# A change to a kernel

A Trainium2 kernel in raw Bass. Each change is traced through the code before it is run; then its result is given, and at the end why.

## The inputs

From the reference program:

~~~python
D_MODEL = 1024
BATCH = 1
SEQ = 256
DEPTH = 1
HEAD_DIM = 64
A_HEADS = 8
DIL_PATTERNS = ((128, 1), (512, 4), (2048, 16))
DIL_BLOCK = 128
B_HEADS = 8
B_KV_HEADS = 2
B_GROUP = B_HEADS // B_KV_HEADS
CMP_LEN = 32
CMP_STRIDE = 16
CMP_HIDDEN = 128
SEL_BLOCK = 64
SEL_TOPN = 16
SEL_Q_CHUNK = 64
CMP_OVERLAP = (1.0, 2.0, 2.0, 2.0, 1.0)
WIN_LEN = 512
WIN_BLOCK = 128
N_BRANCH = 3
REL_BUCKETS = 32
REL_MAX_DIST = 2048
N_HEADS_TOTAL = A_HEADS + B_HEADS
FFN_HIDDEN = ((-(-8 * D_MODEL // 3)) + 255) // 256 * 256
RMS_EPS = 1e-6
A_WIDTH = A_HEADS * HEAD_DIM
B_WIDTH = B_HEADS * HEAD_DIM
KV_WIDTH = B_KV_HEADS * HEAD_DIM
GATE_WIDTH = B_HEADS * N_BRANCH
IN_SPLITS = (A_WIDTH, A_WIDTH, A_WIDTH, B_WIDTH, KV_WIDTH, KV_WIDTH, KV_WIDTH, KV_WIDTH, KV_WIDTH, KV_WIDTH, GATE_WIDTH)
IN_WIDTH = sum(IN_SPLITS)
SCALE = HEAD_DIM ** -0.5
DEPTH_2 = 2
GRID_W = 64
CTX_LEN = 256
ATT_HEADS = 8
ATT_HEAD_DIM = 64
ATT_QK_DIM = ATT_HEADS * 2 * ATT_HEAD_DIM
Q_BLOCK = 128
def setup_inputs(seed=0):
    out = dict(first_inputs(seed))
    for name, value in second_inputs(seed + 1).items():
        if name != "x":
            out[name + "_2"] = value
    return out
def setup_inputs(seed=0):
    import zlib
    import numpy as np
    out = dict(_drawn_inputs(seed))
    spreads = {}
    factors = {'norm1_g': 6.628,
     'rel_bias': 3.438,
     'cmp_k_b1': 8.0,
     'cmp_v_b1': 8.0,
     'norm2_g': 3.781,
     'norm_f_g': 2.703,
     'norm_mix_g_2': 3.022,
     'conv_b_2': 8.0,
     'ssd_d_2': 8.0,
     'ssd_norm_g_2': 5.019,
     'lambda_q1_2': 3.237,
     'lambda_k1_2': 8.0,
     'lambda_q2_2': 6.235,
     'lambda_k2_2': 7.09,
     'attn_subln_g_2': 6.591}
    for name, (base, spread) in spreads.items():
        noise = np.random.default_rng([zlib.crc32(name.encode()), seed]).standard_normal(out[name].shape)
        drawn = base * np.exp(spread * noise) if base else spread * noise
        out[name] = jnp.asarray(drawn.astype(out[name].dtype))
    for name, factor in factors.items():
        out[name] = (out[name] * factor).astype(out[name].dtype)
    return out
~~~

## The kernel

This version passes the check below. Parts that the changes do not touch are left out, as marked.

~~~python
import math
from contextlib import ExitStack
import numpy as np
import concourse.bass as bass
from concourse import mybir
S = 256
T = 512
D = 1024
P = 128
KC = D // P
HD = 64
NEG = -1.0e30
EPS = 1e-6
FFN1 = 2816
FC1 = FFN1 // P
FFC = 4 * D // P
NG = 8
DI = 2048
QKV = 1024
SSD_Z = 3 * QKV
SSD_X = SSD_Z + DI
SSD_B = SSD_X + DI
SSD_C = SSD_B + 1024
SSD_DT = SSD_C + 1024
GATE_A = SSD_DT + 64
GATE_S = GATE_A + D
SLOTS = 10
LINE = 383
C_ID, C_UP, C_LO, C_ONE, C_PERM = 0, 128, 256, 384, 512
C_COS, C_SIN, C_CMP, C_SEL = 640, 896, 1152, 1182
C_END = 1184
PARAM_ROWS = {
# ... lines 33 to 38 left out
PARAM_SIZE = [116, 96, 96, 96, 96, 96]
PHASES = ["setup", "bias", "norm1", "A", "B", "wout1", "norm2", "ffn1", "down1", "normf1"]
# ... lines 41 to 43 left out
NORMS = ["norm1", "norm2", "normf1", "mixnorm0", "mlpnorm0", "mixnorm1", "mlpnorm1", "normend"]
ADA = {"ffn1": (0, 0, 8), "down1": (0, 8, 4), "f10": (1, 0, 8), "f20": (1, 8, 4)}
FWD = [2, 3, 0, 1]
BWD = [3, 2, 1, 0]
FRONT = ("x0", "x1", "B", "C", "z0", "z1")
YORDER = ([2, 3, 0, 1], [0, 1])
def state_parts(l):
    parts = []
    for i, ch in enumerate(YORDER[l]):
        for d, order in enumerate((FWD, BWD)):
            if order.index(ch):
                parts.append((i, d, order.index(ch)))
    return parts
def t5_buckets(dist):
    large = 16 + (np.log(np.maximum(dist, 1).astype(np.float32) / np.float32(16))
                  / math.log(2048 / 16) * 16).astype(np.int32)
    return np.where(dist < 16, dist, np.minimum(large, 31))
def constants():
# ... lines 62 to 86 left out
    lines = np.concatenate([np.tile(dilated, (8, 1)), np.tile(causal, (8, 1))]).astype(np.float32)
    return {"const": c, "onehot": hot, "lines": lines}
def span(at, n):
    return slice(at, at + n)
def chunked(w):
    return w.rearrange("(c p) n -> p c n", p=P)
# ... lines 93 to 97 left out
    def col(key, w, at, n=P, k0=0, k1=KC):
        tiles.append((key, [((0, k1 - k0, 0, n), w[:, k0:k1, at:at + n])]))
    def two(key, w, at0, at1):
        tiles.append((key, [((0, KC, 0, 64), w[:, :, at0:at0 + 64]), ((0, KC, 64, 64), w[:, :, at1:at1 + 64])]))
    def ada(l, u):
        w = chunked(a["ada_w_2"][l])
        for j in range(4):
            tiles.append((("ada", l, u, j), [(None, w[:, 2 * j:2 * j + 2, 512 * u:512 * u + 512])]))
# ... lines 106 to 165 left out
def softmax_units_a():
    units = []
    for h in range(2):
        for qt in range(2):
            units.append(dict(part=64 * h, q=qt * P, k0=0, nk=P * (qt + 1), head=h, qt=qt,
                              out=(64 * h, qt * P), first=True, last=True))
    return units
def softmax_units_b():
    units = []
    for r in range(4):
        for qt in range(2):
            for br in range(3):
                units.append(dict(part=64 * (r % 2), q=qt * P, k0=0, nk=15 if br == 0 else P * (qt + 1), head=r, qt=qt,
                                  branch=br, out=(64 * (r % 2), (r // 2) * S + qt * P), first=br == 0, last=br == 2))
    return units
def units_diff(layer):
    return [(h, qt, 0 if qt < 2 else S, T if qt < 2 else S) for h in range(8) for qt in range(2 if layer else 4)]
def build(nc, a, out):
    fp32 = mybir.dt.float32
    ALU = mybir.AluOpType
    ACT = mybir.ActivationFunctionType
    AX = mybir.AxisListType
# ... lines 188 to 194 left out
    cs_dram = nc.dram_tensor("cs_rows", [64, T], fp32, kind="Internal")
    line_dram = nc.dram_tensor("bias_lines", [16, LINE], fp32, kind="Internal")
    ctx = ExitStack()
    with ctx:
        def sb(name, shape):
            return ctx.enter_context(nc.sbuf_tensor(name, shape, fp32))
        def sem(name):
            return ctx.enter_context(nc.semaphore(name))
        hT = sb("hT", [P, KC, T])
        xnT = sb("xnT", [P, KC, T])
        W = sb("W", [P, SLOTS, KC, P])
        BIG = sb("BIG", [P, 16384])
        TMP = sb("TMP", [P, 13000])
# ... lines 208 to 216 left out
        PSA = ctx.enter_context(nc.psum_tensor("ps", [P, 8, 512], fp32))
        PS = [PSA[:, b, :] for b in range(8)]
# ... lines 219 to 222 left out
        SBANK = [0, 1, 7]
        DEPTH = len(SBANK)
# ... lines 225 to 248 left out
        yz, attT, mT = carve(BIG, (16, T), (KC, T), (KC, T))
        csb, ec, zs = carve(BIG[:, 8192:], (4, 2, 4, P), (4, 4, P), (2, 2, T))
        hid2, = carve(BIG, (FFC, T))
        (tabs, ssq, xs, xc, xcd, cbm, btm, mt, H, ysq) = carve(
            TMP, (4, 4, 64), (T,), (4, T), (2, 4, S), (2, 2, S), (2, 4, P), (T,), (4, 4, P), (2, 3, S), (2, T))
        dtw = carve(BIG[:, 4096:], (T,), (T,), (T,), (T,), (T,), (T,), (4, HD), (T,))
# ... lines 255 to 270 left out
            {k: sem(f"{k}_{x}") for k in ("A", "B", "att")}
            for x in ("scores", "max", "exp", "prob", "probT", "probTs", "value", "kept_out"))
        rnd = {k: sem(f"{k}_round") for k in ("A", "B")}
        kept = {k: sem(f"{k}_kept") for k in ("A", "B", "att")}
# ... lines 275 to 285 left out
        names = ("center", "conv", "xs", "gated", "tr", "btm", "xc", "xcd", "cbm", "states", "h", "skip",
                 "below", "mexp", "mready", "eexp", "ec", "ychunk", "y1", "ysq", "acc")
        ssd = {(l, x): sem(f"ssd{l}_{x}") for l in range(2) for x in names}
        csb_in = [sem(f"cs_broadcast{ch}") for ch in range(4)]
        out_t, out_e, out_d = sem("out_transposed"), sem("out_copied"), sem("out_stored")
        tiles_of = {"wout1": 8, "ffn1": 2 * FC1, "down1": 8}
# ... lines 292 to 299 left out
        def begin(eng, ph):
            if phase_no[ph]:
                eng.wait_ge(phase_done, 3 * phase_no[ph])
        def end(eng):
            eng.drain()
            eng.sem_inc(phase_done, 1)
        def made(eng, key):
            n = number[key]
            eng.wait_ge(slot_used[n % SLOTS], n // SLOTS + 1)
        def flat(v):
            return v.rearrange("p a b -> p (a b)")
        def wide_slot(s):
            return flat(W[:, s, :, :]).rearrange("p (k n) -> p k n", n=512)
        def wide(l):
            return S if l else T
        def segments(n):
            return [(0, 0, S)] + ([(1, S, T)] if n == T else [])
        def tap(l, g, t, k):
            return prmT[:, 2 + 2 * l + k // 3, span(32 * (k % 3) + (2 * g, 2 * g + 1, g + 16, g + 24)[t], 1)]
        block = ctx.enter_context(nc.Block())
        @block.sync
# ... lines 321 to 337 left out
        def _(pool):
# ... lines 339 to 341 left out
            def row(name, src):
                g, r = PARAM_ROWS[name]
                n = src.shape[0]
                pool.dma_start(rows[r:r + n, g, :], src).then_inc(in_rows, 16)
            def vec(v):
                return v.rearrange("(r p) -> r p", p=P)
# ... lines 348 to 374 left out
            for k, x in enumerate(("q1", "k1", "q2", "k2")):
                pool.dma_start(lamv[:, k, :], a[f"lambda_{x}_2"].rearrange("(o l) d -> o (l d)", o=1)
                               .to_broadcast([P, P])).then_inc(in_small, 16)
            begin(pool, "bias")
            pool.dma_start(onehot[0:32, :], a["onehot"]).then_inc(in_w, 16)
            pool.dma_start(lines_c, a["lines"]).then_inc(in_w, 16)
# ... lines 381 to 391 left out
            for l in range(2):
                pool.wait_ge(dt_dve, 9 * l + 7)
                pool.dma_start(cs_dram[:, :], dtw[7][0:64, :]).then_inc(cs_out, 16)
                pool.wait_ge(cs_out, 16 * (l + 1))
                order = YORDER[l]
                n_ch = len(order)
                parts = state_parts(l)
                R = lambda x, n: pool.wait_ge(ssd[l, x], n)
                def broadcast(g, i):
                    ch = order[i]
                    if g:
                        R("mexp", 2 * (n_ch * (g - 1) + i) + 2)
                        R("eexp", len(parts) * (g - 1) + max(k for k, part in enumerate(parts) if part[0] == i) + 1)
                    for d in range(2):
                        pool.dma_start(csb[:, ch, d, :, :], bass.AP(
                            tensor=cs_dram, offset=(g * 4 + 32 * d) * T + ch * P, ap=[[0, P], [T, 4], [1, P]]))\
                            .then_inc(csb_in[ch], 16)
                for i in range(n_ch):
                    broadcast(0, i)
                for g in range(NG):
                    for i, ch in enumerate(order):
                        for k, (place, d, _) in enumerate(parts):
                            if place == i:
# ... lines 415 to 431 left out
        def _(act):
            A = nc.scalar.activation
            def copy(dst, src):
                return A(dst, src, ACT.Copy)
            def squares(name, n):
                k = NORMS.index(name)
                begin(act, name)
                for c in range(KC):
                    A(xnT[:, c, 0:n], hT[:, c, 0:n], ACT.Square).then_inc(n_sq, 1)
                act.wait_ge(n_ms, k + 1)
                A(rb[:, 0:n], rb[:, 0:n], ACT.Sqrt).then_inc(n_rt, 1)
            def shifted(name, l, which, n):
                squares(name, n)
                k = NORMS.index(name)
                for c in range(KC):
                    act.wait_ge(n_x, 8 * k + c + 1)
                    for m, lo, hi in segments(n):
                        A(xnT[:, c, lo:hi], xnT[:, c, lo:hi], ACT.Identity, bias=modc[:, l, 24 * which + c, m:m + 1])
                end(act)
            def soft(name, i, n_units, u, w, pbuf, ptbuf, src, scale, colt):
                base = i * n_units
                act.wait_ge(u_mx[name], base + (w + 1))
                A(pbuf[:, w % DEPTH, 0:u["nk"]], src, ACT.Exp, bias=colt[:, w % DEPTH, 0:1], scale=scale,
                  accum_out=colt[:, w % DEPTH, 1:2]).then_inc(u_ex[name], 1)
            def soft_t(name, i, n_units, u, w, ptbuf):
                act.wait_ge(u_tp[name], i * n_units + (w + 1))
                nk = u["nk"]
                if nk < P:
                    copy(ptbuf[0:nk, w % DEPTH, 0:P], PS[2][0:nk, 0:P]).then_inc(u_pt[name], 1)
                else:
                    copy(ptbuf[:, w % DEPTH, 0:nk], PS[2][:, 0:nk]).then_inc(u_pt[name], 1)
            def soft_all(name, i, src_of, scale, pbuf, ptbuf, colt):
                us = units[name]
                ahead = DEPTH - 1
                for w in range(len(us) + ahead):
                    if w < len(us):
                        soft(name, i, len(us), us[w], w, pbuf, ptbuf, src_of(us[w], w), scale, colt)
                    if w >= ahead:
                        soft_t(name, i, len(us), us[w - ahead], w - ahead, ptbuf)
# ... lines 471 to 481 left out
            act.wait_ge(in_small, 16 * 13)
            A(small[0:64, 2:4], small[0:64, 2:4], ACT.Exp)
            act.wait_ge(set_s, 1)
            A(small[:, 12:16], small[:, 8:12], ACT.Exp).then_inc(set_s, 1)
            end(act)
            begin(act, "bias")
            end(act)
            squares("norm1", S)
# ... lines 490 to 498 left out
                act.sem_inc(rnd["A"], 1)
            end(act)
            begin(act, "B")
            for g in range(2):
# ... lines 503 to 509 left out
                for n, prm in enumerate(("kb1", "vb1")):
                    col = PARAM_ROWS[prm][1]
                    act.wait_ge(cmp_s, g * 4 + (n + 1))
                    A(hidc[:, n, :], PS[3 * n][:, 0:15], ACT.Gelu_apprx_tanh,
                      bias=prmT[:, 0, col:col + 1]).then_inc(cmp_e, 1)
                act.wait_ge(cmp_s, g * 4 + 4)
                copy(kcmp[:, :], PS[1][:, 0:15]).then_inc(cmp_e, 1)
# ... lines 517 to 536 left out
            for l in range(2):
# ... lines 538 to 542 left out
                xb, ax, e, den, z, w2, tot, csr = dtw
                order = YORDER[l]
                n_ch = len(order)
                parts = state_parts(l)
                R = lambda x, n: act.wait_ge(ssd[l, x], n)
                def wide_of(t):
                    return T if t < 3 else n_tok
                def center(g, t):
                    made(act, ("ssd", l, g, FRONT[t]))
                    if g:
                        R("tr", 3 * g)
                        if t < 2:
                            R("skip", 2 * (g - 1) + t + 1)
                        if t == 3:
                            R("ec", len(parts) * g)
                    n = wide_of(t)
                    A(xs[:, t, 0:n], PS[t % 2][:, 0:n], ACT.Copy, scale=tap(l, g, t, 2)).then_inc(ssd[l, "center"], 1)
                def activated(g, t):
                    R("conv", 4 * g + t + 1)
                    n = wide_of(t)
                    A(xs[:, t, 0:n], xs[:, t, 0:n], ACT.Silu, bias=tap(l, g, t, 5)).then_inc(ssd[l, "xs"], 1)
                def gated(g, t):
                    made(act, ("ssd", l, g, f"z{t}"))
                    if g >= 2:
                        R("y1", 2 * (g - 2) + 2)
                    A(zs[:, g % 2, t, 0:n_tok], PS[t][:, 0:n_tok], ACT.Silu).then_inc(ssd[l, "gated"], 1)
                def decays(g, i):
                    ch = order[i]
                    act.wait_ge(csb_in[ch], 32 * (8 * l * (ch < 2) + g + 1))
                    c = n_ch * g + i
                    if c >= 2:
                        R("ychunk", c - 1)
                    for d in range(2):
                        for h in range(4):
                            last = A(mt[:, (2 * c + d) % 4, h, :], csb[:, ch, d, h, :], ACT.Relu, scale=-1.0,
                                     bias=tabs[:, 2, ch, span(g * 4 + 32 * d + h, 1)])
                        last.then_inc(ssd[l, "below"], 1)
                    for d in range(2):
                        R("below", 2 * c + d + 1)
                        m = mt[:, (2 * c + d) % 4, :, :]
                        A(m, m, ACT.Exp, scale=-1.0).then_inc(ssd[l, "mexp"], 1)
                    for k, (place, d, _) in enumerate(parts):
                        if place == i:
                            n = len(parts) * g + k
                            if n >= 4:
                                R("ychunk", n_ch * ((n - 4) // len(parts)) + parts[(n - 4) % len(parts)][0] + 1)
                            A(ec[:, n % 4, :, :], csb[:, ch, d, :, :], ACT.Exp).then_inc(ssd[l, "eexp"], 1)
                def finish(g):
                    for t in range(2):
                        R("y1", 2 * g + t + 1)
                        if g:
                            R("acc", 2 * g - 1)
                        y = yz[:, 2 * g + t, 0:n_tok]
                        A(ysq[:, t, 0:n_tok], y, ACT.Square).then_inc(ssd[l, "ysq"], 1)
                        A(y, y, ACT.Copy, scale=prmT[:, 0, span(64 + 16 * l + 2 * g + t, 1)])
                act.wait_ge(dt_dve, 9 * l + 1)
                A(e[0:64, :], ax[0:64, :], ACT.Exp, scale=-1.0).then_inc(dt_act, 1)
                center(0, 0)
                center(0, 1)
                act.wait_ge(dt_pe, 6 * l + 2)
                copy(flat(tabs[:, 0, :, :]), PS[5][:, 0:256]).then_inc(dt_act, 1)
                act.wait_ge(dt_pe, 6 * l + 3)
                copy(flat(tot), PS[6][:, 0:256]).then_inc(dt_act, 1)
                center(0, 2)
                act.wait_ge(dt_pe, 6 * l + 6)
                A(flat(tabs[:, 3, :, :]), PS[3][:, 0:256], ACT.Exp).then_inc(dt_act, 1)
                act.wait_ge(dt_dve, 9 * l + 8)
                act.drain()
                A(tabs[:, 1, :, :], tabs[:, 1, :, :], ACT.Exp).then_inc(dt_act, 1)
                center(0, 3)
                for t in range(4):
                    activated(0, t)
                for t in range(2):
                    gated(0, t)
                for g in range(NG):
                    more = g < NG - 1
                    R("tr", 3 * g + 1)
                    if g:
                        R("states", 3 * g)
                    copy(btm[:, :], PS[6][:, :]).then_inc(ssd[l, "btm"], 1)
                    decays(g, 0)
                    decays(g, 1)
                    R("xs", 4 * g + 2)
                    for t in range(2):
                        A(yz[:, 2 * g + t, 0:n_tok], xs[:, t, 0:n_tok], ACT.Copy,
                          scale=dcol[:, l, span(2 * g + t, 1)]).then_inc(ssd[l, "skip"], 1)
                    if more:
                        center(g + 1, 0)
                        center(g + 1, 1)
                    if l == 0:
                        decays(g, 2)
                    if more:
                        center(g + 1, 2)
                    if l == 0:
                        decays(g, 3)
                    if more:
                        center(g + 1, 3)
                        for t in range(4):
                            activated(g + 1, t)
                        for t in range(2):
                            gated(g + 1, t)
                    finish(g)
                end(act)
                name = f"att{l}"
                nq = n_tok // P
                us = units[name]
                begin(act, name)
                act.wait_ge(ssd_ms, l + 1)
                A(ssq[:, 0:n_tok], ssq[:, 0:n_tok], ACT.Sqrt).then_inc(ssd_rt, 1)
                def keep(h, t):
                    made(act, ("att", l, h, t))
                    if t == "q":
                        A(qk[:, h % 2, 0, 0:n_tok], PS[4][:, 0:n_tok], ACT.Copy, scale=HD ** -0.5).then_inc(kept["att"], 1)
                    elif t == "k":
                        copy(qk[:, h % 2, 1, :], PS[5][:, :]).then_inc(kept["att"], 1)
                    else:
                        if h >= 2:
                            act.wait_ge(u_pv["att"], 32 * l + (h - 1) * nq)
                        copy(flat(va[:, h % 2, :, :]), PS[4][:, :]).then_inc(kept["att"], 1)
                def prob_t(s):
                    nk = us[s][3]
                    act.wait_ge(u_tp["att"], 32 * l + s + 1)
                    if s >= 2:
                        act.wait_ge(u_pv["att"], 32 * l + s - 1)
                    copy(PTa[:, s % 2, 0:nk], PS[6][:, 0:nk]).then_inc(u_pt["att"], 1)
                def squares_of(s):
                    h, qt = us[s][0:2]
                    act.wait_ge(u_out["att"], 32 * l + s + 1)
                    if s:
                        act.wait_ge(o_sq, 32 * l + s)
                    A(junk[:, :], otm[:, qt, h, :], ACT.Square, accum_out=oss[:, qt, h:h + 1]).then_inc(o_sq, 1)
                for t in "qkv":
                    keep(0, t)
                for s, (h, qt, k0, nk) in enumerate(us):
# ... lines 677 to 680 left out
                    for c in range(2):
                        A(Pa[:, s % 2, c, 0:nk], PS[b + c][:, 0:nk], ACT.Exp, bias=cola[:, s % 4, c:c + 1],
                          accum_out=cola[:, s % 4, 2 + c:3 + c]).then_inc(u_ex["att"], 1)
                    if h < 7 and l == 1 and qt == 1:
# ... lines 685 to 713 left out
                for i in range(8):
                    b = g_before[f"f1{l}"]
                    for n in range(4):
                        made(act, (f"f1{l}", i, n))
                        act.wait_ge(g_free, i * 4 + (b + n + 1))
                        A(fr[:, n, 0:n_tok], PS[4 + n][:, 0:n_tok], ACT.Relu).then_inc(g_mid, 1)
                end(act)
                begin(act, f"f2{l}")
# ... lines 722 to 732 left out
        def _(pe):
            mm = nc.tensor.matmul
            def tile(key):
                n = number[key]
                pe.wait_ge(slot_full[n % SLOTS], full_at[n])
                return W[:, n % SLOTS, :, :]
            def give(last, key):
                last.then_inc(slot_used[number[key] % SLOTS], 1)
            def product(keys, dst, rhs, m=P, chunks=KC):
                k, total = 0, chunks
                for key in keys:
                    w = tile(key)
                    for c in range(min(KC, total - k)):
                        last = mm(dst, w[:, c, 0:m], rhs(k), start=k == 0, stop=k == total - 1)
                        k += 1
                    give(last, key)
                return last
            def token_major(key, dst, tiles, width):
                w = tile(key)
                for t in range(tiles):
                    for c in range(KC):
                        last = mm(dst(t), xnT[:, c, t * P:(t + 1) * P], w[:, c, 0:width],
                                  start=c == 0, stop=c == KC - 1)
                give(last, key)
                return last
            def ada_rows(l, u):
                n = 12 * l + u
                if n >= 2:
                    pe.wait_ge(ada_kept, n - 1)
                for j in range(4):
                    tile(("ada", l, u, j))
                    w = wide_slot(number["ada", l, u, j] % SLOTS)
                    for k in range(2):
                        c = 2 * j + k
                        g = 32 * (c % 4)
                        last = mm(PS[n % 2][g:g + 32, :], cact[:, c, :], w[:, k, :], start=c < 4, stop=c >= 4)
                    give(last, ("ada", l, u, j))
            def ada_columns(l, u):
                n = 12 * l + u
                pe.wait_ge(ada_kept, n + 1)
                if n >= 2:
                    pe.wait_ge(ada_added, n - 1)
                for t in range(4):
                    last = mm(PS[2][:, 8 * (n % 2) + 2 * t:8 * (n % 2) + 2 * t + 2], arow[:, n % 2, t * P:(t + 1) * P],
                              cst[:, C_SEL:C_SEL + 2], start=True, stop=True)
                last.then_inc(ada_cols, 1)
            def ada(ph, i):
                if ph in ADA:
                    l, first, n = ADA[ph]
                    if 0 < i <= n:
                        ada_columns(l, first + i - 1)
                    if i < n:
                        ada_rows(l, first + i)
            def norm(name, n):
                k = NORMS.index(name)
                begin(pe, name)
                for c in range(KC):
                    pe.wait_ge(n_sq, 8 * k + c + 1)
                    last = mm(PS[0][:, 0:n], ones, xnT[:, c, 0:n], start=c == 0, stop=c == KC - 1)
                last.then_inc(n_sum, 1)
                end(pe)
            def scores(name, i, u, w, qa, ka):
                n = len(units[name])
                if w >= DEPTH:
                    pe.wait_ge(u_ex[name], i * n + (w - DEPTH + 1))
                lo = u["part"]
                mm(PS[SBANK[w % DEPTH]][:, 0:u["nk"]], qa, ka, start=True, stop=True).then_inc(u_sc[name], 1)
            def values(name, i, u, w, pbuf, ptbuf, v, obank):
# ... lines 801 to 804 left out
                for kb in range(kbs):
                    r = min(nk, P)
                    last = nc.tensor.transpose(PS[2][0:r, kb * P:(kb + 1) * P], pbuf[:, w % DEPTH, kb * P:kb * P + r], ident)
                last.then_inc(u_tp[name], 1)
                pe.wait_ge(u_pt[name], i * n + (w + 1))
                part, col = u["out"]
                for kb in range(kbs):
                    r = min(nk, P)
                    last = mm(PS[obank][part:part + v(kb).shape[1], col:col + P], v(kb), ptbuf[0:r, w % DEPTH, kb * P:(kb + 1) * P],
                              start=u["first"] and kb == 0, stop=u["last"] and kb == kbs - 1)
                last.then_inc(u_pv[name], 1)
            def soft_all(name, i, qk_of, v_of, pbuf, ptbuf, obank, between={}):
                us = units[name]
                ahead = DEPTH - 1
                for w in range(ahead):
                    scores(name, i, us[w], w, *qk_of(us[w]))
                for w, u in enumerate(us):
                    if w + ahead < len(us):
                        scores(name, i, us[w + ahead], w + ahead, *qk_of(us[w + ahead]))
                    if w in between:
                        between[w]()
                    values(name, i, u, w, pbuf, ptbuf, v_of(u), obank)
# ... lines 827 to 842 left out
            end(pe)
            begin(pe, "bias")
            pe.wait_ge(in_w, 16 * 8)
            mm(PS[0][0:16, 0:LINE], small[0:32, 32:48], onehot[0:32, :], start=True, stop=True).then_inc(line_ps, 1)
# ... lines 847 to 850 left out
            def a_front(i):
                return [lambda: product([("A", i, 0)], PS[4][:, 0:S], x1), lambda: product([("A", i, 1)], PS[5][:, 0:S], x1),
                        lambda: token_major(("A", i, 2), lambda t: PS[6][:, t * P:(t + 1) * P], 2, P)]
            def a_back(i, more):
                pe.wait_ge(rnd["A"], i * 3 + 3)
                pe.wait_ge(kept["A"], i * 3 + 3)
                soft_all("A", i, lambda u: (q1[u["part"]:u["part"] + 64, 0, u["q"]:u["q"] + P],
                                            k1[u["part"]:u["part"] + 64, 0:u["nk"]]),
                         lambda u: (lambda kb: v1[:, kb, u["part"]:u["part"] + 64]), Pb, PT, 3,
                         dict(zip((0, 1, 2), a_front(i + 1))) if more else {})
                pe.drain()
                pe.sem_inc(rnd["A"], 1)
# ... lines 863 to 892 left out
                def operands(u):
                    q = q1[u["part"]:u["part"] + 64, u["head"] // 2, u["q"]:u["q"] + P]
                    return q, [kcmp, k1, k2][u["branch"]][u["part"]:u["part"] + 64, 0:u["nk"]]
                def vals(u):
                    br = u["branch"]
                    return (lambda kb: vcmp[0:15, :]) if br == 0 else (
                        lambda kb: v1[:, kb, 64 * (br - 1):64 * br])
# ... lines 900 to 903 left out
            def dense(ph, times, keys_of, dst, rhs, chunks=KC):
                begin(pe, ph)
                b = g_before[ph]
                n = len(keys_of(0))
                for i in range(times):
                    for t, keys in enumerate(keys_of(i)):
                        pe.wait_ge(g_free, i * n + (b + t + 5 - n))
                        product(keys, dst(t), rhs, chunks=chunks)
                    ada(ph, i)
                if ph in ADA and ADA[ph][2] == times:
                    ada(ph, times)
                end(pe)
            def single(ph):
                return lambda i: [[(ph, i, t)] for t in range(4)]
# ... lines 918 to 923 left out
            for l in range(2):
# ... lines 925 to 931 left out
                begin(pe, ph)
                order = YORDER[l]
                n_ch = len(order)
                parts = state_parts(l)
                R = lambda x, n: pe.wait_ge(ssd[l, x], n)
                def front(g, t):
                    if t >= 2:
                        R("conv", 4 * g + t - 1)
                    elif g:
                        R("gated", 2 * (g - 1) + t + 1)
                    n = T if t < 3 else nt
                    product([("ssd", l, g, FRONT[t])], PS[t % 2][:, 0:n], lambda k: xnT[:, k, 0:n])
                def turned(g):
# ... lines 945 to 949 left out
                    last.then_inc(ssd[l, "tr"], 1)
                    for ch in range(n_ch):
                        last = mm(PS[7][:, ch * P:(ch + 1) * P], xs[:, 2, ch * P:(ch + 1) * P],
                                  xs[:, 3, ch * P:(ch + 1) * P], start=True, stop=True)
# ... lines 954 to 975 left out
                def outputs(g, i):
                    ch = order[i]
                    R("mready", 2 * (n_ch * g + i) + 2)
                    here = [(k, d, n) for k, (place, d, n) in enumerate(parts) if place == i]
# ... lines 980 to 985 left out
                    for pair in range(2):
# ... lines 987 to 993 left out
                        for n, term in enumerate(terms):
                            for half, (lhs, rhs) in enumerate(term):
                                last = mm(PS[2 + pair][64 * half:64 * half + 64, ch * P:(ch + 1) * P], lhs, rhs,
                                          start=n == 0, stop=n == len(terms) - 1)
                    last.then_inc(ssd[l, "ychunk"], 1)
                xb, ax, e, den, z, w2, tot, csr = dtw
                product([("dt", l)], PS[4][0:64, :], xa, 64)
# ... lines 1001 to 1093 left out
                def scores(s):
                    h, qt, k0, nk = us[s]
                    if qt == 0:
                        pe.wait_ge(roped, 8 * l + h + 1)
                    if s >= 2:
                        pe.wait_ge(u_ex["att"], 64 * l + 2 * (s - 1))
                    for c in range(2):
                        last = mm(PS[2 * (s % 2) + c][:, 0:nk], qk[64 * c:64 * c + 64, h % 2, 0, qt * P:(qt + 1) * P],
                                  qk[64 * c:64 * c + 64, h % 2, 1, k0:k0 + nk], start=True, stop=True)
                    last.then_inc(u_sc["att"], 1)
                def turn(s):
                    nk = us[s][3]
                    pe.wait_ge(u_pn["att"], 32 * l + s + 1)
                    if s:
                        pe.wait_ge(u_pt["att"], 32 * l + s)
                    for kb in range(nk // P):
                        last = nc.tensor.transpose(PS[6][:, kb * P:(kb + 1) * P], Pa[:, s % 2, 0, kb * P:(kb + 1) * P], ident)
                    last.then_inc(u_tp["att"], 1)
                def values(s):
                    h, qt, k0, nk = us[s]
                    pe.wait_ge(u_pt["att"], 32 * l + s + 1)
                    if qt == 0:
                        pe.wait_ge(kept["att"], 24 * l + 3 * h + 3)
                    if s:
                        pe.wait_ge(u_out["att"], 32 * l + s)
                    for kb in range(nk // P):
                        last = mm(PS[7][:, qt * P:(qt + 1) * P], PTa[:, s % 2, kb * P:(kb + 1) * P],
                                  va[:, h % 2, k0 // P + kb, :], start=kb == 0, stop=kb == nk // P - 1)
                    last.then_inc(u_pv["att"], 1)
# ... lines 1123 to 1143 left out
                def gates(i):
                    for n, t in enumerate(("ga", "gs")):
                        if i >= 2:
                            pe.wait_ge(m_sig, 16 * l + 2 * (i - 2) + n + 1)
                        else:
                            pe.wait_ge(kept["att"], 24 * l + 24)
                            pe.wait_ge(rot_read, 8 * l + 8)
                            if i == 1:
                                pe.wait_ge(u_pt["att"], 32 * l + len(us))
                                pe.wait_ge(u_out["att"], 32 * l + len(us))
                        product([("merge", l, i, t)], PS[4 + 2 * (i % 2) + n][:, 0:nt], xn)
                def normed(qt):
                    pe.wait_ge(o_nm, 4 * l + qt + 1)
                    for half in range(2):
                        if qt >= 2:
                            pe.wait_ge(o_kept, 8 * l + 2 * (qt - 2) + half + 1)
                        for h in range(4):
                            last = nc.tensor.transpose(PS[2 * (qt % 2) + half][:, h * P:(h + 1) * P],
                                                       otm[:, qt, 4 * half + h, :], ident)
                        last.then_inc(o_tr, 1)
                def merged(i):
                    if i >= 2:
                        pe.wait_ge(m_done, 8 * l + i - 1)
                    else:
                        pe.wait_ge(o_kept, 8 * l + 2 * nq)
                    product([("merge", l, i, "ao")], PS[2 * (i % 2)][:, 0:nt], lambda k: attT[:, k, 0:nt])
                    product([("merge", l, i, "so0"), ("merge", l, i, "so1")], PS[2 * (i % 2) + 1][:, 0:nt],
                            lambda k: yz[:, k, 0:nt], chunks=16)
# ... lines 1172 to 1197 left out
        def _(dve):
            V = nc.vector
            def prm(name, n=1, k=0):
                g, r = PARAM_ROWS[name]
                return prmT[:, g, r + k:r + k + n]
# ... lines 1203 to 1276 left out
            dve.wait_ge(set_s, 2)
            V.tensor_tensor(small[:, 16:18], small[:, 14:16], small[:, 12:14], ALU.subtract)
            dve.wait_ge(set_e, 15)
            dve.drain()
            for l in range(2):
                init = 0.8 - 0.6 * math.exp(-0.3 * l)
                V.tensor_scalar(small[:, 20 + l:21 + l], small[:, 16 + l:17 + l], init, None, ALU.subtract)
                V.tensor_scalar(small[:, 24 + l:25 + l], prm(f"subln{l}"), 1.0 - init, None, ALU.mult)
            end(dve)
            begin(dve, "bias")
            dve.wait_ge(line_ps, 1)
            dve.wait_ge(in_w, 16 * 8)
# ... lines 1289 to 1293 left out
            def bias_table(head, u):
                return biasT[:, head, S - u["nk"]:S]
            begin(dve, "A")
            for i in range(4):
                dve.wait_ge(rnd["A"], i * 3 + 3)
                V.tensor_scalar(biasraw[:, 0:2, :], biasT[:, span(i * 2, 2), :], 1.0, None, ALU.mult)
                soft_all("A", i, Pb, cols, lambda u: biasraw[:, u["head"], S - u["nk"]:S], lambda u: None)
                dve.wait_ge(u_pv["A"], i * 4 + 4)
                V.tensor_scalar(mix1[:, span(i, 1), :], PS[3][:, 0:S].unsqueeze(1), 1.0, None, ALU.mult)
                dve.drain()
                dve.sem_inc(rnd["A"], 1)
            end(dve)
            begin(dve, "B")
            for g in range(2):
                dve.wait_ge(rnd["B"], g * 3 + 3)
                V.tensor_scalar(biasraw[:, 0:4, :], biasT[:, span(g * 4 + 8, 4), :], 1.0, None, ALU.mult)
                made(dve, ("B", g, 6))
                raw = PS[7][:, 0:S].rearrange("p (n l) -> p l n", l=16)
# ... lines 1312 to 1315 left out
                dve.wait_ge(kept["B"], g * 6 + 1)
                V.tensor_scalar(gsel[:, :, :], gate1[:, :, span(g * 12, 12)], 1.0, None, ALU.mult)
                dve.drain()
                soft_all("B", g, Pb, cols,
# ... lines 1320 to 1322 left out
                dve.wait_ge(u_pv["B"], g * 24 + 24)
                V.tensor_scalar(mix1[:, span(g * 2 + 4, 2), :], PS[3][:, :].rearrange("p (c t) -> p c t", c=2),
                                1.0, None, ALU.mult)
                dve.drain()
                dve.sem_inc(rnd["B"], 1)
            end(dve)
            def last_key(ph, i, n, t):
                return (ph, i, {"down1": 3 * t + 2, "f20": 4 * t + 3, "f21": 4 * t + 3}.get(ph, t))
            def residual(ph, times, n, n_tok, gate, l=0):
                begin(dve, ph)
                for i in range(times):
                    for t in range(n):
                        made(dve, last_key(ph, i, n, t))
                        for m, lo, hi in segments(n_tok):
                            h = hT[:, span(i * n + t, 1), lo:hi]
                            ps = PS[4 + t][:, lo:hi].unsqueeze(1)
                            if gate is None:
                                last = V.tensor_tensor(h, ps, h, ALU.add)
                            else:
                                last = V.scalar_tensor_tensor(out=h, in0=ps, scalar=modc[:, l, span(i * n + (gate + t), 1), m:m + 1]
                                                              .rearrange("p a b -> p (a b)"),
                                                              in1=h, op0=ALU.mult, op1=ALU.add)
# ... lines 1345 to 1351 left out
            for i in range(FC1 // 2):
                for n in range(2):
                    made(dve, ("ffn1", i, 2 * n + 1))
                    dve.wait_ge(g_mid, i * 2 + (n + 1))
                    V.tensor_tensor(hid1[:, span(i * 2 + n, 1), :], ffs[:, n, :].unsqueeze(1),
                                    PS[5 + 2 * n][:, 0:S].unsqueeze(1), ALU.mult).then_inc(g_free, 2)
                ada("ffn1", i)
# ... lines 1359 to 1362 left out
            for l in range(2):
# ... lines 1364 to 1403 left out
                V.tensor_scalar(r(ax), r(xb), small[0:64, 2 + l:3 + l], -1.0, ALU.mult, ALU.mult).then_inc(dt_dve, 1)
                order = YORDER[l]
                n_ch = len(order)
                R = lambda x, n: dve.wait_ge(ssd[l, x], n)
                def conv(g, t):
                    R("center", 4 * g + t + 1)
                    n = T if t < 3 else nt
                    acc = xs[:, t, 0:n].rearrange("p (s n) -> p s n", n=S)
                    raw = PS[t % 2][:, 0:n].rearrange("p (s n) -> p s n", n=S)
                    for k in (0, 1, 3, 4):
                        lo, hi = max(0, 2 - k), S - max(0, k - 2)
                        last = V.scalar_tensor_tensor(out=acc[:, :, lo:hi], in0=raw[:, :, lo + k - 2:hi + k - 2],
                                                      scalar=tap(l, g, t, k), in1=acc[:, :, lo:hi],
                                                      op0=ALU.mult, op1=ALU.add)
                        if k < 4:
                            dve.drain()
                    last.then_inc(ssd[l, "conv"], 1)
                def per_head(table, ch, d, g):
                    return tabs[:, table, ch, span(g * 4 + 32 * d, 4)].unsqueeze(2).to_broadcast([P, 4, HD])
                def decayed(g, step):
                    for d, chunks in enumerate((FWD, BWD)):
                        ch = chunks[step]
                        last = V.tensor_tensor(xcd[:, d, step % 2, :].rearrange("p (h e) -> p h e", e=HD),
                                               PS[4 + ch // 2][:, (ch % 2) * S:(ch % 2) * S + S]
                                               .rearrange("p (h e) -> p h e", e=HD), per_head(1, ch, d, g), ALU.mult)
                    last.then_inc(ssd[l, "xcd"], 1)
                def carried(g, step):
                    R("states", 3 * g + step + 1)
                    ps = PS[6 + step % 2][:, :].rearrange("p (d c) -> p d c", d=2)
                    if step == 0:
                        V.tensor_copy(H[:, :, 0, :], ps).then_inc(ssd[l, "h"], 1)
                        return
                    for d, chunks in enumerate((FWD, BWD)):
                        V.tensor_tensor(H[:, d, step, :].rearrange("p (h e) -> p h e", e=HD),
                                        H[:, d, step - 1, :].rearrange("p (h e) -> p h e", e=HD),
                                        per_head(3, chunks[step], d, g), ALU.mult)
                    dve.drain()
                    V.tensor_tensor(H[:, :, step, :], H[:, :, step, :], ps, ALU.add).then_inc(ssd[l, "h"], 1)
                def masked(g, i):
                    for d in range(2):
                        c = 2 * (n_ch * g + i) + d
                        R("mexp", c + 1)
                        V.tensor_tensor(mt[:, c % 4, :, :], mt[:, c % 4, :, :],
                                        cbm[:, d, order[i], :].unsqueeze(1).to_broadcast([P, 4, P]), ALU.mult)\
                            .then_inc(ssd[l, "mready"], 1)
                conv(0, 0)
                conv(0, 1)
                dve.wait_ge(dt_pe, 6 * l + 4)
                V.tensor_copy(r(csr), PS[7][0:64, :]).then_inc(dt_dve, 4)
                dve.wait_ge(dt_pe, 6 * l + 5)
                V.tensor_copy(tabs[:, 2, :, :], PS[2][:, 0:256].rearrange("p (c h) -> p c h", c=4))
                dve.wait_ge(dt_act, 5 * l + 4)
                dve.drain()
                V.tensor_tensor(tabs[:, 1, :, :], PS[3][:, 0:256].rearrange("p (c h) -> p c h", c=4), tabs[:, 2, :, :],
                                ALU.subtract).then_inc(dt_dve, 1)
                dve.wait_ge(dt_act, 5 * l + 5)
                V.tensor_tensor(tabs[:, 1, :, :], tabs[:, 1, :, :], tabs[:, 0, :, :], ALU.mult).then_inc(dt_dve, 1)
                conv(0, 2)
                conv(0, 3)
                for g in range(NG):
                    more = g < NG - 1
                    R("tr", 3 * g + 2)
                    dve.drain()
                    cb = PS[7][:, 0:nt].rearrange("p (c t) -> p c t", t=P)
                    for d, tri in enumerate((upper, lower)):
                        last = V.tensor_tensor(cbm[:, d, 0:n_ch, :], cb, tri.unsqueeze(1).to_broadcast([P, n_ch, P]), ALU.mult)
                    last.then_inc(ssd[l, "cbm"], 1)
                    R("tr", 3 * g + 3)
                    if g:
                        R("states", 3 * g)
                    decayed(g, 0)
                    decayed(g, 1)
                    if g:
                        R("ychunk", n_ch * g)
                    for d in range(2):
                        for b in range(n_ch // 2):
                            last = V.tensor_tensor(
                                xc[:, d, 2 * b:2 * b + 2, :].rearrange("p c (h e) -> p c h e", e=HD),
                                PS[4 + b][:, :].rearrange("p (c h e) -> p c h e", c=2, e=HD),
                                tabs[:, 0, 2 * b:2 * b + 2, span(g * 4 + 32 * d, 4)].unsqueeze(3)
                                .to_broadcast([P, 2, 4, HD]), ALU.mult)
                    last.then_inc(ssd[l, "xc"], 1)
                    if more:
                        conv(g + 1, 0)
                    carried(g, 0)
                    decayed(g, 2)
                    dve.drain()
                    carried(g, 1)
                    if more:
                        conv(g + 1, 1)
                    dve.drain()
                    carried(g, 2)
                    masked(g, 0)
                    if more:
                        conv(g + 1, 2)
                    masked(g, 1)
                    if l == 0:
                        masked(g, 2)
                    if more:
                        conv(g + 1, 3)
                    if l == 0:
                        masked(g, 3)
                    R("skip", 2 * g + 2)
                    R("gated", 2 * g + 2)
                    for t in range(2):
                        R("ychunk", n_ch * (g + 1))
                        y = yz[:, 2 * g + t, 0:nt]
                        V.tensor_tensor(y, y, PS[2 + t][:, 0:nt], ALU.add)
                    dve.drain()
                    for t in range(2):
                        y = yz[:, 2 * g + t, 0:nt]
                        V.tensor_tensor(y, y, zs[:, g % 2, t, 0:nt], ALU.mult).then_inc(ssd[l, "y1"], 1)
                dve.wait_ge(cs_out, 16 * (l + 1))
                end(dve)
                name = f"att{l}"
                nq = nt // P
                us = units[name]
                begin(dve, name)
                dve.wait_ge(ssd_sum, l + 1)
                V.tensor_scalar(ssq[:, 0:nt], PS[0][:, 0:nt], 1.0 / DI, EPS, ALU.mult, ALU.add).then_inc(ssd_ms, 1)
                dve.wait_ge(ssd_rt, l + 1)
                V.reciprocal(ssq[:, 0:nt], ssq[:, 0:nt])
                def rope(h):
                    cs = lambda c: cst[:, c:c + S].unsqueeze(1).to_broadcast([P, 2, S])
                    dve.wait_ge(rot, 8 * l + h + 1)
                    V.tensor_tensor(qkt[:, :, :], PS[5][:, :].rearrange("p (n t) -> p n t", n=2), cs(C_SIN), ALU.mult)\
                        .then_inc(rot_read, 1)
                    V.tensor_tensor(qk[:, h % 2, :, 0:S], qk[:, h % 2, :, 0:S], cs(C_COS), ALU.mult)
                    dve.drain()
                    V.tensor_tensor(qk[:, h % 2, :, 0:S], qk[:, h % 2, :, 0:S], qkt[:, :, :], ALU.add).then_inc(roped, 1)
                def out_of(s):
                    h, qt = us[s][0:2]
                    dve.wait_ge(u_pv["att"], 32 * l + s + 1)
                    V.tensor_scalar(otm[:, qt, h, :], PS[7][:, qt * P:(qt + 1) * P], cola[:, s % 4, 4:5], None, ALU.mult)\
                        .then_inc(u_out["att"], 1)
# ... lines 1539 to 1590 left out
                for i in range(8):
                    for n in range(4):
                        dve.wait_ge(g_mid, i * 4 + (mid + n + 1))
                        f = fr[:, n, 0:nt].unsqueeze(1)
                        V.tensor_tensor(hid2[:, span(i * 4 + n, 1), 0:nt], f, f, ALU.mult).then_inc(g_free, 1)
                    ada(f"f1{l}", i)
                ada(f"f1{l}", 8)
# ... lines 1598 to 1603 left out
NAMES = [
# ... lines 1605 to 1610 left out
def kernel(**inputs):
    import concourse.bacc as bacc
    from concourse.bass_utils import run_bass_kernel_spmd
    nc = bacc.Bacc("TRN2", target_bir_lowering=False, num_devices=1)
    arrays, aps = {}, {}
    for name, value in [(n, np.ascontiguousarray(inputs[n])) for n in NAMES] + list(constants().items()):
        arrays[f"in_{name}"] = value
        aps[name] = nc.dram_tensor(f"in_{name}", value.shape, mybir.dt.from_np(value.dtype), kind="ExternalInput").ap()
    out = nc.dram_tensor("out_0", (1, S, D), mybir.dt.float32, kind="ExternalOutput").ap()
    build(nc, aps, out)
    r = run_bass_kernel_spmd(nc, [arrays], core_ids=[0])
    return r.results[0]["out_0"]
~~~

## The check

Each version is built for the chip and then run in the instruction-level simulator with its race detector on. The run must end, and the outputs must be finite and agree with the reference within bounds. A version can fail by a data race, a semaphore race, a deadlock, NaN or inf, wrong values, a read of memory that it has not written, or a refusal by the build. The simulator fills memory that was never written with NaN and refuses most reads of bytes that still belong to an earlier tile.

## Change 1, to the kernel above

~~~diff
--- before.py
+++ after.py
@@ -568,19 +568,11 @@
                     A(zs[:, g % 2, t, 0:n_tok], PS[t][:, 0:n_tok], ACT.Silu).then_inc(ssd[l, "gated"], 1)
                 def decays(g, i):
                     ch = order[i]
-                    act.wait_ge(csb_in[ch], 32 * (8 * l * (ch < 2) + g + 1))
                     c = n_ch * g + i
-                    if c >= 2:
-                        R("ychunk", c - 1)
-                    for d in range(2):
-                        for h in range(4):
-                            last = A(mt[:, (2 * c + d) % 4, h, :], csb[:, ch, d, h, :], ACT.Relu, scale=-1.0,
-                                     bias=tabs[:, 2, ch, span(g * 4 + 32 * d + h, 1)])
-                        last.then_inc(ssd[l, "below"], 1)
                     for d in range(2):
                         R("below", 2 * c + d + 1)
                         m = mt[:, (2 * c + d) % 4, :, :]
-                        A(m, m, ACT.Exp, scale=-1.0).then_inc(ssd[l, "mexp"], 1)
+                        A(m, m, ACT.Exp).then_inc(ssd[l, "mexp"], 1)
                     for k, (place, d, _) in enumerate(parts):
                         if place == i:
                             n = len(parts) * g + k
@@ -629,11 +621,10 @@
                     if more:
                         center(g + 1, 0)
                         center(g + 1, 1)
-                    if l == 0:
-                        decays(g, 2)
                     if more:
                         center(g + 1, 2)
                     if l == 0:
+                        decays(g, 2)
                         decays(g, 3)
                     if more:
                         center(g + 1, 3)
@@ -1439,6 +1430,17 @@
                                         per_head(3, chunks[step], d, g), ALU.mult)
                     dve.drain()
                     V.tensor_tensor(H[:, :, step, :], H[:, :, step, :], ps, ALU.add).then_inc(ssd[l, "h"], 1)
+                def below(g, i):
+                    ch = order[i]
+                    dve.wait_ge(csb_in[ch], 32 * (8 * l * (ch < 2) + g + 1))
+                    c = n_ch * g + i
+                    if c >= 2:
+                        R("ychunk", c - 1)
+                    for d in range(2):
+                        for h in range(4):
+                            last = V.tensor_scalar(mt[:, (2 * c + d) % 4, h, :], csb[:, ch, d, h, :],
+                                                   tabs[:, 2, ch, span(g * 4 + 32 * d + h, 1)], 0.0, ALU.subtract, ALU.min)
+                        last.then_inc(ssd[l, "below"], 1)
                 def masked(g, i):
                     for d in range(2):
                         c = 2 * (n_ch * g + i) + d
@@ -1483,6 +1485,8 @@
                                 tabs[:, 0, 2 * b:2 * b + 2, span(g * 4 + 32 * d, 4)].unsqueeze(3)
                                 .to_broadcast([P, 2, 4, HD]), ALU.mult)
                     last.then_inc(ssd[l, "xc"], 1)
+                    below(g, 0)
+                    below(g, 1)
                     if more:
                         conv(g + 1, 0)
                     carried(g, 0)
@@ -1496,8 +1500,11 @@
                     masked(g, 0)
                     if more:
                         conv(g + 1, 2)
+                    if l == 0:
+                        below(g, 2)
                     masked(g, 1)
                     if l == 0:
+                        below(g, 3)
                         masked(g, 2)
                     if more:
                         conv(g + 1, 3)
~~~

### Trace

1. The hunks, in order.
 - Hunk 1, ACT `decays`: loses the `csb_in` wait, the `ychunk` wait for `c >= 2`, and the eight `Relu` writes of `mt` with their `below` increments. The `Exp` of `mt` loses `scale=-1.0`.
 - Hunk 2, ACT loop: `center(g + 1, 2)` (`xs[:, 2]`, PS[0]) now precedes `decays(g, 2)`.
 - Hunk 3, DVE: new `below(g, i)`. It reads `csb` and `tabs[:, 2]`, writes `mt`, waits on `csb_in` and `ychunk`, and increments `below`.
 - Hunk 4, DVE: `below(g, 0)` and `below(g, 1)` after `xc`.
 - Hunk 5, DVE: for l = 0, `below(g, 2)` after `conv(g + 1, 2)`, and `below(g, 3)` after `masked(g, 1)`.

2. Arithmetic. The old value was relu(tabs − csb), then exp of its negative. The new one is `ALU.subtract, ALU.min` on csb, tabs, 0.0: min(csb − tabs, 0), then a plain exp. Since −max(0, tabs − csb) = min(0, csb − tabs), the results agree in sign and in clamp. Masked-out entries stay at exp ≤ 1, so no overflow appears.

3. Operand legality. Output `mt[:, k, h, :]` and input `csb[:, ch, d, h, :]` are both [128, 128] fp32 in SBUF. The scalar `tabs[:, 2, ch, span(.., 1)]` is [128, 1] fp32, with an immediate 0.0 second. The Trainium skill's page on VectorE allows a [P, 1] operand read per partition and an fp32 immediate. The kernel already mixes these in `small[0:64, 2 + l:3 + l], -1.0`. Every operand starts at partition 0, and no VectorE instruction in this kernel has two SBUF tensor inputs that start in different quadrants, so the two-quadrant hang cannot arise. Input and output are disjoint, so a two-port mode is harmless to values. Indices: g = 7, d = 1, h = 3 gives 28 + 32 + 3 = 63, inside 64.

4. Is `tabs[:, 2]` complete before DVE reads it? It is written by `V.tensor_copy(tabs[:, 2, :, :], ...)` on DVE. Program order alone would not do for a same-engine read. A `dve.drain()` follows directly, and another stands at the head of each g. Those drains close it.

5. Who makes `csb` visible?
 - DVE waits `csb_in[ch] >= 32 * (8 * l * (ch < 2) + g + 1)`. Two DMAs of 16 make 32 per round. l = 0: g = 0 → 32, g = 3 → 128, g = 7 → 256. l = 1, ch 0: g = 0 → 288, g = 7 → 512. Channels 2 and 3 are used only in layer 0.
 - ACT still reads `csb` for `ec` without its own DMA wait. Before that, it passes `R("below", 2 * c + d + 1)` for d = 1, i.e. 2c + 2, which only DVE's `below` for the same chunk supplies, after its DMA wait. The read is ordered transitively.

6. Can the next broadcast overwrite `csb` under DVE's read, or raise `csb_in` before the wait? Pool's `broadcast(g, i)` waits `mexp` 2·(n_ch·(g−1)+i)+2 and the chunk's last `eexp`. That `mexp` comes after both `below` counts, hence after DVE's eight reads and its wait. For l = 0, g = 1, i = 2: mexp ≥ 6 means c = 2 was exponentiated, after below ≥ 6. Both concerns close on this chain.

7. `mt` slots, four deep, two per chunk.
 - c = 0 takes slots 0, 1; c = 1 takes 2, 3; c = 2 takes 0, 1 again. It waits `ychunk` ≥ 1, the completion of chunk 0's outputs.
 - Middle: g = 3, i = 2, c = 14, waits ychunk ≥ 13, chunk 12's. Last: c = 31 waits ≥ 30, chunk 29's.
 - Layer 1: g = 7, i = 1, c = 15 waits ≥ 14, chunk 13's.
 - That PE read needed `mready`, which needed `mexp`, so all older accesses precede the overwrite. Only the fourth head increments; DVE's queue is strict FIFO, and heads 0 to 2 are ahead on it. ACT reads the block only after that count.
 - Then `masked` waits `mexp` c + 1 (its own c = 2·chunk + d) before rereading. The three writers are serialized.

8. `below` counts: DVE issues chunks in order 0, 1, 2, 3 per group, two increments each, eight per group in layer 0 and four in layer 1. ACT's last wait is 2·31 + 2 = 64 in layer 0 and 32 in layer 1. Only DVE increments, so no foreign increment can satisfy a wait.

9. Does moving `center(g + 1, 2)` ahead race on `xs[:, 2]`? It waits `R("tr", 3 * (g + 1))`, all three of group g's turned counts. The printed cb matmul, reading `xs[:, 2]` and `xs[:, 3]`, belongs to `turned`, so it lies within them as far as the visible lines show; `turned` is partly left out. In layer 1 this center already ran with no decays before it beyond chunks 0 and 1. For PS[0], the front product waits conv(g+1, 0), and `made` orders ACT after that product. Nothing in `decays(g, 2)` protected either.

10. Deadlock: the first pair. DVE reaches `below(g, 0)` having passed ychunk n_ch·g. It needs 4g − 1 and then 4g in layer 0, both already met. Its DMA was requested by Pool on group g − 1's `mexp` and `eexp`, which ACT finishes in that group. Pool's multiplication lines are left out. ACT's `btm` copy precedes `decays(g, 0)`, so PE's states do not lose `btm` to the new wait.

11. Deadlock: the second pair, layer 0, g = 0.
 - DVE: conv(1, 0), carries 0 and 1, conv(1, 1), carry 2, masked 0, conv(1, 2), below 2, masked 1, below 3, masked 2, conv(1, 3), masked 3.
 - ACT: decays 0, 1, skip, center(1, 0), center(1, 1), center(1, 2), decays 2, decays 3, center(1, 3).
 - conv(1, 2) needs center(1, 2). With the old ACT order it would wait behind decays 2, which needs below 2, which sits after conv(1, 2): a cycle. The moved center breaks it.
 - center(1, 2) needs front(1, 2), which needs conv(1, 0), already issued.
 - below 2 needs ychunk 1, supplied after masked 0. below 3 needs ychunk 2, supplied after masked 1. decays 3 needs only below 8. conv(1, 3) needs center(1, 3), after decays 3, which DVE has fed by then.

12. Could PE place a front before these outputs that needs a later conv? The loop is left out, but the old program constrains it: old ACT reached center(1, 2) only after ychunk 1, so a product needing conv(1, 2) could not precede outputs(0, 0). Likewise old center(1, 3) came after decays 3 and ychunk 2, so a product needing conv(1, 3) could not precede outputs(0, 1). front(1, 3) needs conv(1, 1), now issued before both. No new cycle follows.

13. The `ec` side. parts has six entries in layer 0. For k = 4 (i = 3), n − 4 is part 0, so ACT waits ychunk 4g + 1; for k = 5 it waits 4g + 2. Both are already needed by `below(g, 3)`. Outputs 0 and 1 use parts 0 and 1, made by decays 0 and 1, ahead of the waits in decays 2 and 3. At g = 7, `more` is false and centers and convs vanish; the remaining below/masked chain still alternates as in step 11.

14. Layer change. Layer 1's first `below` has c = 0 and 1 without a `ychunk` wait. `end` and `begin` bring the three compute engines together first, and `mt` is a distinct TMP carve from `tabs`, `xs` and `H` (12800 of 13000 words).

15. Forecast: no fault found. The riskiest new access is ACT's `ec` read of `csb` without a DMA wait, closed by `R("below", 2 * c + d + 1)` behind DVE's `csb_in` wait. The riskiest order is conv(g+1, 2) against `below(g, 2)`, closed by the moved `center(g + 1, 2)`. What risk remains is in PE's and Pool's left-out lines. The version should pass.

Verdict before the run: it passes the check (chance of passing: 90 in 100).

### Result

The version passed the check. It also gave the right result on a Trainium2 chip.

## Why change 1 passed

A near version deadlocked:

~~~text
DeadlockException: Deadlock detected!
simulate(): machine quiescent with 12 timeline(s) still parked — deadlock:
  Core 0: DVE waits for ACT, ACT waits for DVE.
  Core 0: DVE is stuck at I-14158 (TensorScalarPtr, kernel.py:1407): ssd0_center (Sem195) is 6 and must be >= 7. ACT I-2285 (Activation, kernel.py:559) would add 1, but comes 5 instructions after I-2278, where ACT is stuck; 25 more instructions would add to it.
  Core 0: ACT is stuck at I-2278 (Activation, kernel.py:575): ssd0_below (Sem207) is 4 and must be >= 5. DVE I-14170 (TensorScalarPtr, kernel.py:1442) would add 1, but comes 11 instructions after I-14158, where DVE is stuck; 59 more instructions would add to it.
[cut]
~~~

From that version to this one:

~~~diff
--- before.py
+++ after.py
@@ -622,9 +622,8 @@
                         center(g + 1, 0)
                         center(g + 1, 1)
-                    if l == 0:
-                        decays(g, 2)
                     if more:
                         center(g + 1, 2)
                     if l == 0:
+                        decays(g, 2)
                         decays(g, 3)
                     if more:
~~~

The easiest place to break was layer 0's crossing order between ACT and DVE. `below` now runs on DVE, so `decays(g, 2)` on ACT must wait `R("below", 2 * c + d + 1)` for work that DVE issues only after `conv(g + 1, 2)`. That conv waits `R("center", 4 * g + t + 1)`, an increment from ACT's `center(g + 1, 2)`. The moved call, with `center(g + 1, 2)` ahead of `decays(g, 2)`, keeps the two queues from crossing.

The near version kept the old ACT order, and its message gives both halves. DVE needs `ssd0_center` at 7, which is conv(1, 2), while it stands at 6. ACT needs `ssd0_below` at 5, which is chunk 2 of group 0, while it stands at 4. Each increment lies behind the other engine's stalled instruction. The rule comes from the code and the message: in-order queues must not each wait on something later in the other.

Data order also holds. DVE waits `csb_in` before reading `csb`, and ACT's `ec` read follows the second `below` count of the same chunk. Pool's `mexp` and `eexp` waits keep the next broadcast off those reads. The `ychunk` wait moved with the writes of `mt`, and drains stand between the `tabs[:, 2]` copy and its new DVE reader. The value is unchanged: min(csb − tabs, 0) is −relu(tabs − csb).

The trace in hindsight. Step 11 decided it and named the very cycle that the near version shows. One statement in it is false: "decays 3 needs only below 8". At g = 0, `decays(0, 3)` also makes `ec` parts n = 4 and 5, which wait `ychunk` 1 and 2; step 13 has these waits, and `below(0, 3)` already requires 2, so the conclusion stands. Steps 9, 10 and 12 rested in part on left-out lines of `turned`, Pool and PE. The pass settles their deadlock doubts for this build. For the `xs[:, 2]` order in step 9, the simulator's race detector found nothing, and the chip run gave the right result.

To carry over. When a producing step moves from one engine to another, list both in-order queues around every pair of waits that now run in opposite directions, and check that the two engines do not each wait for an increment queued behind the other's wait. Move the step's DMA wait and buffer-reuse wait with it.
